# A change to a kernel

A Trainium2 kernel in Tile. Each change is traced through the code before it is run; then its result is given, and at the end why.

## The inputs

From the reference program:

~~~python
D_MODEL = 2048
BATCH = 1
SEQ = 256
DEPTH = 1
GRID_W = 64
EPS = 1e-6
ROPE_THETA = 10000.0
DA_HEADS = 4
DA_HEAD_DIM = 128
DA_WIDTH = DA_HEADS * 2 * DA_HEAD_DIM
Q_BLOCK = 128
NA_HEADS = 8
NA_HEAD_DIM = 128
NA_WIDTH = NA_HEADS * NA_HEAD_DIM
NA_KH_MAX = 8
NA_KW = 16
D_FF = 4 * D_MODEL
N_BRANCHES = 2
IN_SPLITS = [DA_WIDTH, DA_WIDTH, DA_WIDTH, NA_WIDTH, NA_WIDTH, NA_WIDTH, N_BRANCHES * D_MODEL]
IN_COLS = sum(IN_SPLITS)
PE_DIM = 256
MIX_WIDTH = D_MODEL
ML_WIDTH = MIX_WIDTH // 2
ML_HEADS = 4
ML_DV = ML_WIDTH // ML_HEADS
ML_DQK = ML_DV // 2
ML_QK = ML_HEADS * ML_DQK
ML_CONV = 4
ML_CHUNK = 64
HG_WIDTH = MIX_WIDTH - ML_WIDTH
HG_EXPAND = 128
HG_HEADS = HG_WIDTH // HG_EXPAND
HG_DV = HG_WIDTH // HG_HEADS
HG_FDIM = HG_HEADS * HG_EXPAND
HG_CHUNK = 64
SPLIT_SIZES = (ML_QK, ML_QK, ML_WIDTH, ML_WIDTH, ML_WIDTH, ML_HEADS, ML_HEADS,
               HG_FDIM, HG_FDIM, HG_WIDTH, HG_WIDTH)
IN_COLS_2 = sum(SPLIT_SIZES)
_drawn_inputs = setup_inputs
def setup_inputs(seed=0):
    out = dict(first_inputs(seed))
    for name, value in second_inputs(seed + 1).items():
        if name != "x":
            out[name + "_2"] = value
    return out
def setup_inputs(seed=0):
    import zlib
    import numpy as np
    out = dict(_drawn_inputs(seed))
    spreads = {}
    factors = {'na_rpb': 3.279,
     'conv_b_2': 8.0,
     'ml_b_i_2': 64.0,
     'ml_norm_w_2': 8.0,
     'hg_lb_2': 3.043,
     'hg_norm_w_2': 5.051,
     'pe_norm_w_2': 40.51}
    for name, (base, spread) in spreads.items():
        noise = np.random.default_rng([zlib.crc32(name.encode()), seed]).standard_normal(out[name].shape)
        drawn = base * np.exp(spread * noise) if base else spread * noise
        out[name] = __import__('jax').numpy.asarray(drawn.astype(out[name].dtype))
    for name, factor in factors.items():
        out[name] = (out[name] * factor).astype(out[name].dtype)
    return out
~~~

## The kernel

This version passes the check below.

~~~python
import math
from contextlib import ExitStack
import numpy as np
import concourse.bass as bass
import concourse.tile as tile
from concourse import mybir
F32 = mybir.dt.float32
F32R = mybir.dt.float32r
I8 = mybir.dt.int8
I32 = mybir.dt.int32
AF = mybir.ActivationFunctionType
ALU = mybir.AluOpType
AX = mybir.AxisListType
P = 128
T = 256
D = 2048
EPS = 1e-6
SCALE = 128.0 ** -0.5
LAMBDA_INIT = 0.8 - 0.6 * math.exp(0.0)
NEG = -1e30
C_MIX, C_MLP, C_N2, C_PE = 0, 16, 32, 48
C_SUB, C_LAM, C_CW, C_CB, C_LB, C_BIF = 64, 66, 70, 102, 110, 126
C_ML = 134
NCOL = 150
K_ID, K_ONE = 0, 128
NCONST = 256
K_WIN, K_ROPE = 0, 64
NCONST_A = 64 + 2 * T
K_U, K_TRI = 0, 128
NCONST_C = 384
class Acts:
    def __init__(self):
        self.tiles = []
    def both(self, kt):
        return self.tiles[kt // 2][:, kt % 2, :, :].rearrange("p s t -> p (s t)")
    def hi(self, kt, t=None):
        x = self.tiles[kt // 2][:, kt % 2, 0, :]
        return x if t is None else x[:, t * P : (t + 1) * P]
    def lo(self, kt, t=None):
        x = self.tiles[kt // 2][:, kt % 2, 1, :]
        return x if t is None else x[:, t * P : (t + 1) * P]
def body(nc, tc, a, tap=lambda n, x: None):
    with ExitStack() as ctx:
        _body(ctx, nc, tc, a, tap)
def _body(ctx, nc, tc, a, tap):
    V, S, G, TE = nc.vector, nc.scalar, nc.gpsimd, nc.tensor
    def pool(name, bufs=1, psum=False, stack=ctx):
        kw = {"space": bass.MemoryType.PSUM} if psum else {}
        return stack.enter_context(tc.tile_pool(name=name, bufs=bufs, **kw))
    cpool = pool("const")
    rawp = pool("raw", 3)
    wp = pool("wsplit", 4)
    actp = pool("act", 16)
    mmp = pool("mm", 4, True)
    tpp = pool("tp", 2, True)
    atp = pool("at", 2, True)
    uid = [0]
    def nm(s):
        uid[0] += 1
        return f"{s}_{uid[0]}"
    def ps_mm():
        return mmp.tile([P, 512], F32, tag="mm", name=nm("mm"))
    def ps_tp():
        return tpp.tile([P, 512], F32, tag="tp", name=nm("tp"))
    def ps_at():
        return atp.tile([P, 512], F32, tag="at", name=nm("at"))
    def act2():
        return actp.tile([P, 2, 2, T], F32R, tag="act", name=nm("act"))
    def split_w(r):
        wh = wp.tile([P, 1024], F32R, tag="wh", name=nm("wh"))
        wl = wp.tile([P, 1024], F32R, tag="wl", name=nm("wl"))
        S.activation(wh, r, AF.Copy)
        V.tensor_tensor(wl, r, wh.bitcast(F32), ALU.subtract)
        return wh, wl
    def load_unit(src):
        raw = rawp.tile([P, 2048], F32, tag="raw", name=nm("raw"))
        nc.sync.dma_start(raw, src)
        parts = []
        for h in range(2):
            parts.append(split_w(raw[:, h * 1024 : (h + 1) * 1024]))
        return parts
    pending = []
    def flush():
        while pending:
            pending.pop(0)()
    def panel(src, acts, nunits, lead=1):
        ps = [ps_mm(), ps_mm()]
        nk = nunits * 4
        def step(t, kt, parts):
            k = kt % 4
            wh, wl = (w[:, (k % 2) * 512 : (k % 2 + 1) * 512] for w in parts[k // 2])
            h, l = acts.hi(kt, t), acts.lo(kt, t)
            TE.matmul(ps[t], h, wh, start=(kt == 0), stop=False)
            TE.matmul(ps[t], h, wl, start=False, stop=False)
            TE.matmul(ps[t], l, wh, start=False, stop=(kt == nk - 1))
        last = []
        for u in range(nunits):
            parts = load_unit(src[u])
            if u >= nunits - lead:
                last.append((u, parts))
                continue
            for kt in range(4 * u, 4 * u + 4):
                for t in range(2):
                    step(t, kt, parts)
            if u == 0:
                flush()
        for t in range(2):
            for u, parts in last:
                for kt in range(4 * u, 4 * u + 4):
                    step(t, kt, parts)
        return ps
    def chunk_mm(ps, parts, acts, nk, w0=0):
        for kt in range(nk):
            i = w0 + kt
            wh, wl = (w[:, (i % 8) * P : (i % 8 + 1) * P] for w in parts[i // 8])
            if kt == nk - 1:
                TE.matmul(ps[:, 0:T], wl, acts.hi(kt), start=False, stop=False)
                TE.matmul(ps, wh, acts.both(kt), start=False, stop=True)
            else:
                TE.matmul(ps, wh, acts.both(kt), start=(kt == 0), stop=False)
                TE.matmul(ps[:, 0:T], wl, acts.hi(kt), start=False, stop=False)
    def chunk(src, acts):
        parts = load_unit(src)
        ps = ps_mm()
        chunk_mm(ps, parts, acts, 16)
        flush()
        return ps
    def halves(out, ps, lo):
        S.activation(lo, ps[:, T : 2 * T], AF.Copy)
        V.tensor_tensor(out, ps[:, 0:T], lo, ALU.add)
    cst = cpool.tile([P, NCONST], F32, name="cst")
    cols = cpool.tile([P, NCOL], F32, name="cols")
    eps = cpool.tile([P, 1], F32, name="eps")
    one1 = cpool.tile([P, 1], F32, name="one1")
    V.memset(eps, EPS)
    V.memset(one1, 1.0)
    ident = cst[:, K_ID : K_ID + P]
    ones = cst[:, K_ONE : K_ONE + P]
    def col(i):
        return cols[:, i : i + 1]
    small_n = [0]
    def small(w):
        return cpool.tile([P, w], F32, name=nm("s"))
    def rstd(ss, n, dim):
        sd = small(n)
        S.activation(sd, ss, AF.Sqrt, bias=eps, scale=1.0 / dim)
        r = small(n)
        V.reciprocal(r, sd)
        return r
    def load_sqrt(after):
        S.activation(small(1), after, AF.Sqrt)
    def split(acts, kt, src, colscale=None):
        n = src.shape[1]
        if kt // 2 == len(acts.tiles):
            acts.tiles.append(act2())
        tl = acts.tiles[kt // 2]
        if colscale is None:
            h, l = (tl[:, kt % 2 : kt % 2 + n, s, :] for s in range(2))
            S.activation(h, src, AF.Copy)
            V.tensor_tensor(l, src, h.bitcast(F32), ALU.subtract)
        else:
            for i in range(n):
                h, l = acts.hi(kt + i), acts.lo(kt + i)
                S.activation(h, src[:, i, :], AF.Copy, scale=colscale(kt + i))
                V.scalar_tensor_tensor(l, src[:, i, :], colscale(kt + i), h.bitcast(F32), ALU.mult, ALU.subtract)
    def split_T(acts, kt0, n, src, colscale=None):
        for k in range(0, n, 2):
            tp = ps_tp().rearrange("p (k t) -> p k t", t=T)
            for i in range(2):
                for t in range(2):
                    TE.transpose(tp[:, i, t * P : (t + 1) * P], src(t)[:, (k + i) * P : (k + i + 1) * P], ident)
            split(acts, kt0 + k, tp, colscale)
    def row_of(r, dst):
        ps = ps_tp()
        for t in range(2):
            dg = cpool.tile([P, P], F32, tag="diag", name=nm("diag"))
            V.tensor_scalar(dg, ident, r[:, t : t + 1], None, ALU.mult)
            TE.matmul(ps[:, t * P : (t + 1) * P], ones, dg, start=True, stop=True)
        S.activation(dst, ps[:, 0:T], AF.Copy)
    def sumsq(src, accum, junk, scale=1.0):
        S.activation(junk, src, AF.Square, scale=scale, accum_out=accum)
    xn = Acts()
    stackA = ExitStack()
    gA = pool("gA", 12, stack=stackA)
    tA = pool("tA", 1, stack=stackA)
    def g4A(shape, dt=F32):
        return gA.tile(shape, dt, tag="g4", name=nm("g4"))
    def z2(shape=(P, 512), tag="z", bufs=3, p=None):
        return (p or tA).tile(list(shape), F32, tag=tag, name=nm(tag), bufs=bufs)
    def later(tile_, src, after):
        G.tensor_copy(tile_[0:1, 0:1], after)
        nc.gpsimd.dma_start(tile_, src)
    cols0 = tA.tile([P, 16], F32, name="cols0")
    nc.gpsimd.dma_start(cols0, a["cols"][:, C_MIX : C_MIX + 16])
    S.activation(small(1), one1, AF.Copy)
    xts, raws = [], []
    for g in range(8):
        if g % 2 == 0:
            xts.append(g4A([P, 4, T]))
            raws.append(rawp.tile([P, 2048], F32, tag="raw", name=nm("raw")))
        n = 2 if g == 0 else 1
        for j in range(n):
            k0, k1 = 2 * g + 2 * j // n, 2 * g + 2 * (j + 1) // n
            nc.sync.dma_start(xts[-1][:, k0 % 4 : k0 % 4 + k1 - k0, :], a["xT"][:, k0:k1, :])
            sl = slice(j * 1024 // n, (j + 1) * 1024 // n)
            nc.sync.dma_start(raws[-1][:, g % 2 * 1024 : (g % 2 + 1) * 1024][:, sl], a["w_0"][g][:, sl])
    warm = ps_at()
    zero = tA.tile([P, 512], F32, name="zero", tag="junk", bufs=1)
    V.memset(zero, 0.0)
    for i in range(2):
        TE.matmul(warm, zero[:, 0:P], zero, start=True, stop=True)
    first = [ps_mm() for _ in range(3)] + [ps_at()]
    for g in range(8):
        xn.tiles.append(act2())
        raw = raws[g // 2][:, g % 2 * 1024 : (g % 2 + 1) * 1024]
        wh = wp.tile([P, 1024], F32R, tag="wh", name=nm("wh"))
        wl = wp.tile([P, 1024], F32R, tag="wl", name=nm("wl"))
        n = 2 if g == 0 else 1
        for j in range(2):
            kt = 2 * g + j
            c, h, x = cols0[:, kt : kt + 1], xn.hi(kt), xts[g // 2][:, kt % 4, :]
            S.activation(h, x, AF.Copy, scale=c)
            V.scalar_tensor_tensor(xn.lo(kt), x, c, h.bitcast(F32), ALU.mult, ALU.subtract)
            if j < n:
                sl = slice(j * 1024 // n, (j + 1) * 1024 // n)
                S.activation(wh[:, sl], raw[:, sl], AF.Copy)
                V.tensor_tensor(wl[:, sl], raw[:, sl], wh[:, sl].bitcast(F32), ALU.subtract)
        def mm(j, c, part):
            kt = 2 * g + j
            sl = slice((4 * j + c) * P, (4 * j + c + 1) * P)
            if part == 0:
                TE.matmul(first[c], wh[:, sl], xn.both(kt), start=(kt == 0), stop=(kt == 15))
            else:
                TE.matmul(first[c][:, 0:T], wl[:, sl], xn.hi(kt), start=False, stop=False)
        if g < 7:
            for j in range(2):
                for part in range(2):
                    for c in range(4):
                        mm(j, c, part)
        else:
            for c in range(4):
                for j, part in ((0, 0), (0, 1), (1, 1), (1, 0)):
                    mm(j, c, part)
        if g == 1:
            there = xn.hi(2 * g)[0:1, 0:1].bitcast(F32)
            cstA = tA.tile([P, NCONST_A], F32, name="cstA")
            later(cstA, a["constsA"], there)
    rope_q = cstA[:, K_ROPE : K_ROPE + 2 * T].rearrange("p (s t) -> p s t", t=T)
    def rope_chunk(ps, dst, tabs):
        z, sw, lo = (z2([P, T], "z") for _ in range(3))
        halves(z, ps, lo)
        for i in range(2):
            S.activation(sw[64 * i : 64 * i + 64], z[64 - 64 * i : 128 - 64 * i], AF.Copy)
        G.tensor_tensor(sw, sw, tabs[:, 1, :], ALU.mult)
        V.tensor_tensor(z, z, tabs[:, 0, :], ALU.mult)
        V.tensor_tensor(dst, z, sw, ALU.add)
    w_q = a["w_q"]
    qaT = [g4A([P, 4, T]) for _ in range(2)]
    for c in range(8):
        rope_chunk(first[c] if c < 4 else chunk(w_q[c - 4], xn), qaT[c // 4][:, c % 4, :], rope_q)
    later(cols, a["cols"], qaT[0][0:1, 0, 0:1])
    later(cst, a["consts"], qaT[0][0:1, 0, 0:1])
    ss1 = small(8)
    for i in range(4):
        xp = g4A([P, 2, 512])
        G.tensor_copy(xp[0:1, 0, 0:1], qaT[0][0:1, 0, 0:1])
        nc.sync.dma_start(xp, a["x"][:, :, i * 512 : (i + 1) * 512])
        for t in range(2):
            sumsq(xp[:, t, :], ss1[:, t * 4 + i : t * 4 + i + 1], z2([P, 512], "junk", 1))
    ss1r = small(2)
    V.tensor_reduce(ss1r, ss1.rearrange("p (t i) -> p t i", i=4), AX.X, ALU.add)
    r1 = rstd(ss1r, 2, D)
    r1s = small(2)
    V.tensor_scalar(r1s, r1, SCALE, None, ALU.mult)
    w_k = [chunk(w_q[4 + c], xn) for c in range(2)]
    r1row = tA.tile([P, T], F32, name="r1row")
    row_of(r1, r1row)
    rope_k = tA.tile([P, 2, T], F32, name="rope_k")
    G.tensor_tensor(rope_k, rope_q, r1row.unsqueeze(1).to_broadcast([P, 2, T]), ALU.mult)
    lam_pr = small(2)
    V.tensor_tensor(lam_pr, cols[:, C_LAM : C_LAM + 2], cols[:, C_LAM + 2 : C_LAM + 4], ALU.mult)
    lam_ps = ps_at()
    TE.matmul(lam_ps[:, 0:2], ones, lam_pr, start=True, stop=True)
    lam_e = small(2)
    S.activation(lam_e, lam_ps[:, 0:2], AF.Exp)
    neglam = small(1)
    V.tensor_scalar(neglam, lam_e[:, 1:2], lam_e[:, 0:1], LAMBDA_INIT, ALU.subtract, ALU.subtract)
    def v_panels(src, acts, r, alloc):
        vt = [alloc([P, 1024]) for _ in range(2)]
        for p in range(2):
            ps = panel(src[p], acts, 4)
            for t in range(2):
                S.activation(vt[t][:, p * 512 : (p + 1) * 512], ps[t], AF.Copy, scale=r[:, t : t + 1])
        return vt
    kaT = [g4A([P, 4, T]) for _ in range(2)]
    for c in range(8):
        rope_chunk(w_k[c] if c < 2 else chunk(w_q[4 + c], xn), kaT[c // 4][:, c % 4, :], rope_k)
    w_v = a["w_v"]
    va = v_panels(w_v[0:2], xn, r1, g4A)
    oa = Acts()
    ss_a = small(8)
    o_raw = [g4A([P, 2, 2, T]) for _ in range(2)]
    for h in range(4):
        pT_ps = ps_tp().rearrange("p (k t) -> p k t", t=T)
        for q in range(2):
            sc = ps_at().rearrange("p (c k) -> p c k", k=T)
            for c in range(2):
                i = (2 * h + c) % 4
                TE.matmul(sc[:, c, :], qaT[h // 2][:, i, q * P : (q + 1) * P], kaT[h // 2][:, i, :], start=True, stop=True)
            nmx = small(2)
            V.tensor_reduce(nmx, sc, AX.X, ALU.max, negate=True)
            V.tensor_scalar(nmx, nmx, r1s[:, q : q + 1], None, ALU.mult)
            e = z2([P, 2, T], "e", 2)
            sm = small(2)
            for c in range(2):
                S.activation(e[:, c, :], sc[:, c, :], AF.Exp, bias=nmx[:, c : c + 1], scale=r1s[:, q : q + 1], accum_out=sm[:, c : c + 1])
            rs = small(2)
            V.reciprocal(rs, sm)
            c1 = small(1)
            V.tensor_tensor(c1, rs[:, 1:2], neglam, ALU.mult)
            V.tensor_scalar(e[:, 0, :], e[:, 0, :], rs[:, 0:1], None, ALU.mult)
            pr = z2([P, T], "p", 2)
            V.scalar_tensor_tensor(pr, e[:, 1, :], c1, e[:, 0, :], ALU.mult, ALU.add)
            for k in range(2):
                TE.transpose(pT_ps[:, k, q * P : (q + 1) * P], pr[:, k * P : (k + 1) * P], ident)
        pT = z2([P, 2, T], "pT", 2)
        S.activation(pT, pT_ps, AF.Copy)
        o_ps = ps_at().rearrange("p (q v) -> p q v", v=T)
        for q in range(2):
            for k in range(2):
                TE.matmul(o_ps[:, q, :], pT[:, k, q * P : (q + 1) * P], va[k][:, h * T : (h + 1) * T], start=(k == 0), stop=(k == 1))
        S.activation(o_raw[h // 2][:, h % 2, :, :], o_ps, AF.Copy)
        for q in range(2):
            sumsq(o_raw[h // 2][:, h % 2, q, :], ss_a[:, 2 * h + q : 2 * h + q + 1], z2([P, T], "p", 2))
    rs_a = rstd(ss_a, 8, T)
    for h in range(4):
        on_t = []
        for q in range(2):
            z = z2([P, T], "p", 2)
            V.tensor_scalar(z, o_raw[h // 2][:, h % 2, q, :], rs_a[:, 2 * h + q : 2 * h + q + 1], 1.0 - LAMBDA_INIT, ALU.mult, ALU.mult)
            on_t.append(z)
        split_T(oa, 2 * h, 2, lambda t: on_t[t], lambda kt: col(C_SUB + kt % 2))
    qnT = [g4A([P, 4, T]) for _ in range(2)]
    knT = [g4A([P, 4, T]) for _ in range(2)]
    for c in range(8):
        halves(qnT[c // 4][:, c % 4, :], chunk(w_q[12 + c], xn), z2([P, T], "z"))
    for c in range(8):
        d = knT[c // 4][:, c % 4, :]
        halves(d, chunk(w_q[20 + c], xn), z2([P, T], "z"))
        G.tensor_tensor(d, d, r1row, ALU.mult)
    vn = v_panels(w_v[2:4], xn, r1, g4A)
    on = Acts()
    win = cstA[:, K_WIN : K_WIN + 64]
    bias = None
    for h in range(8):
        if h % 4 == 0:
            bias = tA.tile([P, 24, 64], F32, tag="bias", name=nm("bias"), bufs=1)
            G.tensor_copy(bias[0:1, 0, 0:1], qaT[1][0:1, 3, 0:1] if h == 0 else qnT[1][0:1, 3, 0:1])
            nc.gpsimd.dma_start(bias, a["rpb"][:, 6 * h : 6 * h + 24, :])
            G.tensor_tensor(bias, bias, win.unsqueeze(1).to_broadcast([P, 24, 64]), ALU.add)
        sc = ps_at().rearrange("p (q k) -> p q k", k=T)
        for q in range(2):
            TE.matmul(sc[:, q, :], qnT[h // 4][:, h % 4, q * P : (q + 1) * P], knT[h // 4][:, h % 4, :], start=True, stop=True)
        s2 = z2([P, 2, T], "e", 2)
        for q in range(2):
            u0 = 6 * (h % 4) + 2 - 2 * q
            V.scalar_tensor_tensor(
                s2[:, q, :], sc[:, q, :], r1s[:, q : q + 1], bias[:, u0 : u0 + 4, :].rearrange("p u c -> p (u c)"),
                ALU.mult, ALU.add,
            )
        nmx = small(2)
        V.tensor_reduce(nmx, s2, AX.X, ALU.max, negate=True)
        sm = small(2)
        for q in range(2):
            S.activation(s2[:, q, :], s2[:, q, :], AF.Exp, bias=nmx[:, q : q + 1], accum_out=sm[:, q : q + 1])
        rs = small(2)
        V.reciprocal(rs, sm)
        pT_ps = ps_tp().rearrange("p (k t) -> p k t", t=T)
        for q in range(2):
            V.tensor_scalar(s2[:, q, :], s2[:, q, :], rs[:, q : q + 1], None, ALU.mult)
            for k in range(2):
                TE.transpose(pT_ps[:, k, q * P : (q + 1) * P], s2[:, q, k * P : (k + 1) * P], ident)
        pT = z2([P, 2, T], "pT", 2)
        S.activation(pT, pT_ps, AF.Copy)
        o_ps = ps_at()[:, 0:T]
        for k in range(2):
            TE.matmul(o_ps, vn[k][:, h * P : (h + 1) * P], pT[:, k, :], start=(k == 0), stop=(k == 1))
        split(on, h, o_ps.unsqueeze(1))
    gates = [g4A([P, 4, T]) for _ in range(8)]
    for c in range(32):
        g = gates[c // 4][:, c % 4, :]
        halves(g, chunk(w_q[28 + c], xn), z2([P, T], "z"))
        G.tensor_tensor(g, g, r1row, ALU.mult)
        S.activation(g, g, AF.Sigmoid)
    mixed = Acts()
    for c in range(16):
        parts = load_unit(a["w_br"][c])
        ps = [ps_mm(), ps_mm()]
        for b, acts in enumerate((oa, on)):
            g = gates[4 * b + c // 4][:, c % 4, :]
            z, lo = z2([P, T], "zm", 4), z2([P, T], "z")
            chunk_mm(ps[b], parts, acts, 8, 8 * b)
            halves(z, ps[b], lo)
            G.tensor_tensor(g, g, z, ALU.mult)
        ga, gb = gates[c // 4][:, c % 4, :], gates[4 + c // 4][:, c % 4, :]
        V.tensor_tensor(ga, ga, gb, ALU.add)
        split(mixed, c, ga.unsqueeze(1))
    stackA.close()
    resp = pool("res")
    ee = [resp.tile([P, D], F32, name=f"ee{t}") for t in range(2)]
    res = [resp.tile([P, D], F32, name=f"res{t}") for t in range(2)]
    stackB = ExitStack()
    accp = pool("acc", 1, stack=stackB)
    tB = pool("tB", 1, stack=stackB)
    wrow = accp.tile([P, D], F32, name="wrow")
    yw = [accp.tile([P, D], F32, name=f"yw{t}") for t in range(2)]
    for t in range(2):
        nc.gpsimd.dma_start(res[t], a["x"][:, t, :])
    nc.gpsimd.dma_start(wrow, a["rows"][0:1, 0:D].to_broadcast([P, D]))
    pT = accp.tile([P, 2, T], F32, name="pT")
    nc.gpsimd.dma_start(pT, a["pT"])
    pa = Acts()
    pa.tiles.append(accp.tile([P, 2, 2, T], F32R, name="pa"))
    split(pa, 0, pT)
    def embed(u):
        parts = load_unit(a["w_pe"][u])
        for c in range(2):
            ps = [ps_at(), ps_at()] if c == 0 else [ps_mm(), ps_mm()]
            for k in range(2):
                wh, wl = (w[:, c * 512 : (c + 1) * 512] for w in parts[k])
                for t in range(2):
                    h, l = pa.hi(k, t), pa.lo(k, t)
                    TE.matmul(ps[t], h, wh, start=(k == 0), stop=False)
                    TE.matmul(ps[t], h, wl, start=False, stop=False)
                    TE.matmul(ps[t], l, wh, start=False, stop=(k == 1))
            for t in range(2):
                o = (2 * u + c) * 512
                pending.append(lambda t=t, o=o, p=ps[t]: S.activation(ee[t][:, o : o + 512], p, AF.Copy))
    def post_norm(acts, cbase, ss, more=None):
        ssn = small(8)
        for t in range(2):
            s2 = small(1)
            V.tensor_reduce(s2, ss[:, 4 * t : 4 * t + 4], AX.X, ALU.add)
            r = rstd(s2, 1, D)
            if more is not None:
                V.tensor_tensor(r, r, more[:, t : t + 1], ALU.mult)
            for p in range(4):
                sl = slice(p * 512, (p + 1) * 512)
                V.scalar_tensor_tensor(res[t][:, sl], yw[t][:, sl], r, res[t][:, sl], ALU.mult, ALU.add)
        for p in range(4):
            sl = slice(p * 512, (p + 1) * 512)
            split_T(acts, 4 * p, 4, lambda t: res[t][:, sl], lambda kt: col(cbase + kt))
            if p == 0:
                flush()
        for p in range(4):
            sl = slice(p * 512, (p + 1) * 512)
            for t in range(2):
                sumsq(res[t][:, sl], ssn[:, t * 4 + p : t * 4 + p + 1], z2([P, 512], "junk", 1, tB))
        s2n = small(2)
        V.tensor_reduce(s2n, ssn.rearrange("p (t i) -> p t i", i=4), AX.X, ALU.add)
        return rstd(s2n, 2, D)
    ss_y = small(8)
    for p in range(4):
        sl = slice(p * 512, (p + 1) * 512)
        ps = panel(a["w_out"][p], mixed, 4, 2 if p == 3 else 1)
        for t in range(2):
            if p == 3:
                load_sqrt(ss_y[:, t * 4 + 2 : t * 4 + 3])
            sumsq(ps[t], ss_y[:, t * 4 + p : t * 4 + p + 1], z2([P, 512], "junk", 1, tB))
            V.tensor_tensor(yw[t][:, sl], ps[t], wrow[:, sl], ALU.mult)
    embed(0)
    h2 = Acts()
    r2 = post_norm(h2, C_MLP, ss_y)
    nc.gpsimd.dma_start(wrow, a["rows"][0:1, D : 2 * D].to_broadcast([P, D]))
    r2q = small(2)
    V.tensor_tensor(r2q, r2, r2, ALU.mult)
    ss_d = small(8)
    for qt in range(4):
        u = Acts()
        for c in range(16):
            ps = chunk(a["w_up"][16 * qt + c], h2)
            z, lo = z2([P, T], "zu", 4, tB), z2([P, T], "z", 3, tB)
            halves(z, ps, lo)
            V.scalar_tensor_tensor(z, z, 0.0, z, ALU.max, ALU.mult)
            split(u, c, z.unsqueeze(1))
        for p in range(4):
            sl = slice(p * 512, (p + 1) * 512)
            ps = panel(a["w_down"][qt * 4 + p], u, 4, 2 if qt == 3 and p == 3 else 1)
            for t in range(2):
                if qt == 3 and p == 3:
                    load_sqrt(ss_d[:, t * 4 + 2 : t * 4 + 3])
                if qt == 0:
                    S.activation(yw[t][:, sl], ps[t], AF.Copy)
                else:
                    V.tensor_tensor(yw[t][:, sl], yw[t][:, sl], ps[t], ALU.add)
                if qt == 3:
                    sumsq(yw[t][:, sl], ss_d[:, t * 4 + p : t * 4 + p + 1], z2([P, 512], "junk", 1, tB), r2q[:, t : t + 1])
                    G.tensor_tensor(yw[t][:, sl], yw[t][:, sl], wrow[:, sl], ALU.mult)
    embed(1)
    u2 = Acts()
    r3 = post_norm(u2, C_N2, ss_d, r2q)
    stackB.close()
    stackC = ExitStack()
    gC = pool("gC", 7, stack=stackC)
    tC = pool("tC", 1, stack=stackC)
    def g4C(shape, dt=F32):
        return gC.tile(shape, dt, tag="g4", name=nm("g4"))
    def zC(shape=(P, 512), tag="z", bufs=2):
        return tC.tile(list(shape), F32, tag=tag, name=nm(tag), bufs=bufs)
    w_in2 = a["w_in2"]
    cstC = tC.tile([P, NCONST_C], F32, name="cstC")
    nc.gpsimd.dma_start(cstC, a["constsC"])
    lmask = tC.tile([P, 8, P], I8, name="lmask")
    lmask4 = g4C([P, 8, P], I32)
    nc.gpsimd.dma_start(lmask4, a["lmask"])
    G.tensor_copy(lmask, lmask4)
    lmax = small(8)
    V.tensor_tensor(lmax, cols[:, C_LB : C_LB + 8], cols[:, C_LB + 8 : C_LB + 16], ALU.max)
    le = small(16)
    for i in range(2):
        V.tensor_tensor(le[:, 8 * i : 8 * i + 8], cols[:, C_LB + 8 * i : C_LB + 8 * i + 8], lmax, ALU.subtract)
    S.activation(le, le, AF.Exp)
    lb, omlb = small(8), small(8)
    lsum = small(8)
    V.tensor_tensor(lsum, le[:, 0:8], le[:, 8:16], ALU.add)
    V.reciprocal(lsum, lsum)
    V.tensor_tensor(lb, le[:, 0:8], lsum, ALU.mult)
    V.tensor_scalar(omlb, lb, -1.0, 1.0, ALU.mult, ALU.add)
    r3row = tC.tile([P, T], F32, name="r3row")
    row_of(r3, r3row)
    w_q2 = a["w_q2"]
    hi_v = v_panels(w_in2[0:2], u2, r3, lambda s: actp.tile(s, F32, tag="act", name=nm("hi")))
    o_hg = []
    ss_h = small(16)
    def hgrn_group(g):
        f, kk, q = g4C([P, 4, T]), g4C([P, 4, T]), g4C([P, 4, T])
        for i in range(4):
            h = 4 * g + i
            z = zC([P, T], "zf", 2)
            halves(z, chunk(w_q2[8 * g + i], u2), zC([P, T], "zl", 1))
            G.tensor_tensor(z, z, r3row, ALU.mult)
            S.activation(f[:, i, :], z, AF.Sigmoid)
            S.activation(kk[:, i, :], z, AF.Sigmoid, scale=-1.0)
            V.tensor_scalar(f[:, i, :], f[:, i, :], omlb[:, h : h + 1], lb[:, h : h + 1], ALU.mult, ALU.add)
            V.tensor_scalar(kk[:, i, :], kk[:, i, :], omlb[:, h : h + 1], None, ALU.mult)
        for i in range(4):
            halves(q[:, i, :], chunk(w_q2[8 * g + 4 + i], u2), zC([P, T], "zl", 1))
        A = tC.tile([P, 3, 4, P], F32, tag="A", name=nm("A"), bufs=1)
        G.memset(A[:, 0:2], 0.0)
        def level(l):
            for blk in range(2):
                bs = slice(blk * P, (blk + 1) * P)
                ps = ps_at().rearrange("p (h t) -> p h t", t=P)
                for h in range(4):
                    TE.matmul(ps[:, h, :], kk[:, h, bs], q[:, h, bs], start=True, stop=True)
                V.copy_predicated(A[:, blk], lmask[:, l, :].unsqueeze(1).to_broadcast([P, 4, P]), ps)
        level(7)
        V.tensor_tensor(q, q, f, ALU.mult)
        tot = f.rearrange("p h t -> p (h t)")
        for l in range(7):
            b = 1 << l
            n = 1024 // (2 * b)
            level(l)
            qv = q.rearrange("p h t -> p (h t)").rearrange("p (n two b) -> p n two b", two=2, b=b)
            kv = kk.rearrange("p h t -> p (h t)").rearrange("p (n two b) -> p n two b", two=2, b=b)
            tv = tot.rearrange("p (n two) -> p n two", two=2)
            tl = tv[:, :, 0:1].to_broadcast([P, n, b])
            tr = tv[:, :, 1:2].to_broadcast([P, n, b])
            V.tensor_tensor(qv[:, :, 1, :], qv[:, :, 1, :], tl, ALU.mult)
            V.tensor_tensor(kv[:, :, 0, :], kv[:, :, 0, :], tr, ALU.mult)
            if l < 6:
                nt = zC([P, 512 >> (l % 2)], f"tot{l % 2}", 1)[:, 0:n]
                V.tensor_tensor(nt, tv[:, :, 0], tv[:, :, 1], ALU.mult)
                tot = nt
        ps = ps_at().rearrange("p (h t) -> p h t", t=P)
        for h in range(4):
            TE.matmul(ps[:, h, :], kk[:, h, 0:P], q[:, h, P:T], start=True, stop=True)
        S.activation(A[:, 2], ps, AF.Copy)
        o = g4C([P, 2, 512])
        for t in range(2):
            ps = ps_at()
            for h in range(4):
                hs = slice((4 * g + h) * P, (4 * g + h + 1) * P)
                po = ps[:, h * P : (h + 1) * P]
                if t == 0:
                    TE.matmul(po, A[:, 0, h, :], hi_v[0][:, hs], start=True, stop=True)
                else:
                    TE.matmul(po, A[:, 2, h, :], hi_v[0][:, hs], start=True, stop=False)
                    TE.matmul(po, A[:, 1, h, :], hi_v[1][:, hs], start=False, stop=True)
            S.activation(o[:, t, :], ps, AF.Copy, scale=r3[:, t : t + 1])
            sq = zC()
            G.tensor_tensor(sq, o[:, t, :], o[:, t, :], ALU.mult)
            V.tensor_reduce(
                ss_h[:, t * 8 + 4 * g : t * 8 + 4 * g + 4], sq.rearrange("p (h v) -> p h v", v=P), AX.X, ALU.add
            )
        o_hg.append(o)
    hgrn_group(0)
    hgrn_group(1)
    cq = [g4C([P, 4, T]) for _ in range(2)]
    for p in range(2):
        cin = g4C([P, 4, T + 3])
        G.memset(cin[:, :, 0:3], 0.0)
        for i in range(4):
            c = 4 * p + i
            z = zC([P, T], "zf", 2)
            halves(z, chunk(w_q2[16 + c], u2), zC([P, T], "zl", 1))
            G.tensor_tensor(cin[:, i, 3 : 3 + T], z, r3row, ALU.mult)
            d = cq[p][:, i, :]
            V.tensor_scalar(d, cin[:, i, 0:T], col(C_CW + c * 4), col(C_CB + c), ALU.mult, ALU.add)
            for k in range(1, 4):
                V.scalar_tensor_tensor(d, cin[:, i, k : k + T], col(C_CW + c * 4 + k), d, ALU.mult, ALU.add)
        for i in range(2):
            sg = zC()
            dv = cq[p][:, 2 * i : 2 * i + 2, :].rearrange("p h t -> p (h t)")
            S.activation(sg, dv, AF.Sigmoid)
            G.tensor_tensor(dv, dv, sg, ALU.mult)
    qT, kT = cq
    gw = zC()[:, 0:128]
    gwh = tC.tile([P, 128], F32R, name="gwh")
    gwl = tC.tile([P, 128], F32R, name="gwl")
    nc.gpsimd.dma_start(gw, a["w_if"])
    S.activation(gwh, gw, AF.Copy)
    V.tensor_tensor(gwl, gw, gwh.bitcast(F32), ALU.subtract)
    gps = ps_at()
    gate = tC.tile([P, 2, 8], F32, name="gate")
    for kt in range(16):
        wh, wl = gwh[:, kt * 8 : kt * 8 + 8], gwl[:, kt * 8 : kt * 8 + 8]
        if kt == 15:
            TE.matmul(gps[0:8, 0:T], wl, u2.hi(kt), start=False, stop=False)
            TE.matmul(gps[0:8, :], wh, u2.both(kt), start=False, stop=True)
        else:
            TE.matmul(gps[0:8, :], wh, u2.both(kt), start=(kt == 0), stop=False)
            TE.matmul(gps[0:8, 0:T], wl, u2.hi(kt), start=False, stop=False)
    grow = zC().rearrange("p (s t) -> p s t", t=T)[0:8]
    S.activation(grow[:, 1, :], gps[0:8, T : 2 * T], AF.Copy)
    V.tensor_tensor(grow[:, 0, :], gps[0:8, 0:T], grow[:, 1, :], ALU.add)
    gtp = ps_tp()
    for t in range(2):
        TE.transpose(gtp[:, t * 8 : t * 8 + 8], grow[:, 0, t * P : (t + 1) * P], ident[0:8, 0:8])
        V.scalar_tensor_tensor(
            gate[:, t, :], gtp[:, t * 8 : t * 8 + 8], r3[:, t : t + 1], cols[:, C_BIF : C_BIF + 8], ALU.mult, ALU.add
        )
    fpre = gate[:, :, 4:8]
    ipre = gate[:, :, 0:4]
    def s8(n="s8"):
        return cpool.tile([P, 2, 4], F32, name=nm(n))
    ab, lf, mn = s8(), s8(), s8()
    S.activation(ab, fpre, AF.Abs)
    S.activation(ab, ab, AF.Exp, scale=-1.0)
    S.activation(ab, ab, AF.Ln, bias=one1)
    V.tensor_scalar(mn, fpre, 0.0, None, ALU.min)
    V.tensor_tensor(lf, mn, ab, ALU.subtract)
    Bp = ps_at()
    U = cstC[:, K_U : K_U + P]
    TE.matmul(Bp[:, 0:4], U, lf[:, 0, :], start=True, stop=True)
    TE.matmul(Bp[:, 4:8], ones, lf[:, 0, :], start=True, stop=False)
    TE.matmul(Bp[:, 4:8], U, lf[:, 1, :], start=False, stop=True)
    Bc, aj = s8(), s8()
    V.tensor_copy(Bc, Bp[:, 0:8].rearrange("p (t h) -> p t h", h=4))
    V.tensor_tensor(aj, ipre, Bc, ALU.subtract)
    rp = ps_at()
    for t in range(2):
        TE.transpose(rp[0:4, t * P : (t + 1) * P], aj[:, t, :], ident)
    mrows = g4C([4, 2 * (P + T) + T])
    rows = [mrows[:, i * (P + T) : (i + 1) * (P + T)] for i in range(2)]
    for i in range(2):
        G.memset(rows[i][:, 0:P], -3.0e38)
    V.tensor_copy(rows[0][:, P:], rp[0:4, 0:T])
    for i in range(8):
        s = 1 << i
        src, dst = rows[i % 2], rows[(i + 1) % 2]
        V.tensor_tensor(dst[:, P:], src[:, P:], src[:, P - s : P + T - s], ALU.max)
    mrow = mrows[:, 2 * (P + T) :]
    V.tensor_scalar(mrow, rows[0][:, P:], 0.0, None, ALU.max)
    mp = ps_at()
    for t in range(2):
        TE.transpose(mp[:, t * 4 : t * 4 + 4], mrow[:, t * P : (t + 1) * P], ident[0:4, 0:4])
    fl = s8()
    V.tensor_tensor(fl, mp[:, 0:8].rearrange("p (t h) -> p t h", h=4), Bc, ALU.add)
    S.activation(fl, fl, AF.Exp, scale=-1.0)
    vx = [g4C([P, 4, 257]) for _ in range(2)]
    for t in range(2):
        G.memset(vx[t][:, :, 256:257], 1.0)
    for p in range(2):
        ps = panel(w_in2[2 + p], u2, 4)
        for t in range(2):
            S.activation(
                vx[t][:, 2 * p : 2 * p + 2, 0:256], ps[t].rearrange("p (h v) -> p h v", v=256), AF.Copy,
                scale=r3[:, t : t + 1],
            )
    num = [actp.tile([P, 1024], F32, tag="act", name=nm("num")) for _ in range(2)]
    dm, ss_m = s8(), s8()
    tri2 = cstC[:, K_TRI : K_TRI + T]
    for h in range(4):
        mb = ps_tp()[:, 0:T]
        TE.matmul(mb, ident[0:4, h : h + 1].to_broadcast([4, P]), mrow, start=True, stop=True)
        sp = ps_at()
        TE.matmul(sp[:, 0:T], kT[:, h, 0:P], qT[:, h, :], start=True, stop=True)
        TE.matmul(sp[:, T : T + P], kT[:, h, P:T], qT[:, h, P:T], start=True, stop=True)
        e = zC()
        V.tensor_tensor(e[:, 0:T], tri2, mb, ALU.subtract)
        V.tensor_tensor(e[:, T : T + P], tri2[:, 0:P], mb[:, P:T], ALU.subtract)
        S.activation(e[:, 0:T], e[:, 0:T], AF.Exp, bias=aj[:, 0, h : h + 1])
        S.activation(e[:, T : T + P], e[:, T : T + P], AF.Exp, bias=aj[:, 1, h : h + 1])
        V.scalar_tensor_tensor(e[:, 0 : T + P], sp[:, 0 : T + P], SCALE, e[:, 0 : T + P], ALU.mult, ALU.mult)
        for t in range(2):
            np_ = ps_at()[:, 0:257]
            if t == 0:
                TE.matmul(np_, e[:, 0:P], vx[0][:, h, :], start=True, stop=True)
            else:
                TE.matmul(np_, e[:, P:T], vx[0][:, h, :], start=True, stop=False)
                TE.matmul(np_, e[:, T : T + P], vx[1][:, h, :], start=False, stop=True)
            S.activation(num[t][:, h * 256 : (h + 1) * 256], np_[:, 0:256], AF.Copy)
            S.activation(dm[:, t, h : h + 1], np_[:, 256:257], AF.Abs)
            sumsq(num[t][:, h * 256 : (h + 1) * 256], ss_m[:, t, h : h + 1], zC([P, 256], "zl", 1))
    V.tensor_tensor(dm, dm, fl, ALU.max)
    V.tensor_tensor(dm, dm, dm, ALU.mult)
    V.tensor_scalar(dm, dm, EPS * 256.0, None, ALU.mult)
    V.tensor_tensor(ss_m, ss_m, dm, ALU.add)
    sd = s8()
    S.activation(sd, ss_m, AF.Sqrt, scale=1.0 / 256.0)
    rm = s8()
    V.reciprocal(rm, sd)
    rh = rstd(ss_h, 16, P)
    y = Acts()
    so = [actp.tile([P, 1024], F32, tag="act", name=nm("so")) for _ in range(2)]
    for p in range(2):
        ps = panel(w_in2[4 + p], u2, 4)
        sl = slice(p * 512, (p + 1) * 512)
        for t in range(2):
            S.activation(so[t][:, sl], ps[t], AF.Sigmoid, scale=r3[:, t : t + 1])
    for p in range(2):
        ps = panel(w_in2[6 + p], u2, 4)
        sl = slice(p * 512, (p + 1) * 512)
        for t in range(2):
            sz = zC()
            S.activation(sz, ps[t], AF.Sigmoid, scale=r3[:, t : t + 1])
            V.scalar_tensor_tensor(sz, ps[t], r3[:, t : t + 1], sz, ALU.mult, ALU.mult)
            G.tensor_tensor(so[t][:, sl], so[t][:, sl], sz, ALU.mult)
            for h in (2 * p, 2 * p + 1):
                hs = slice(h * 256, (h + 1) * 256)
                V.scalar_tensor_tensor(so[t][:, hs], num[t][:, hs], rm[:, t, h : h + 1], so[t][:, hs], ALU.mult, ALU.mult)
        pending.append(lambda p=p, sl=sl: split_T(y, 4 * p, 4, lambda t: so[t][:, sl], lambda kt: col(C_ML + kt)))
    for g in range(2):
        o = o_hg[g]
        for t in range(2):
            ov = o[:, t, :].rearrange("p (h v) -> p h v", v=P)
            rb = rh[:, t * 8 + 4 * g : t * 8 + 4 * g + 4].unsqueeze(2).to_broadcast([P, 4, P])
            G.tensor_tensor(ov, ov, rb, ALU.mult)
    for p in range(2):
        ps = panel(w_in2[8 + p], u2, 4)
        o = o_hg[p]
        for t in range(2):
            sg = zC()
            S.activation(sg, ps[t], AF.Sigmoid, scale=r3[:, t : t + 1])
            V.scalar_tensor_tensor(sg, ps[t], r3[:, t : t + 1], sg, ALU.mult, ALU.mult)
            V.tensor_tensor(o[:, t, :], o[:, t, :], sg, ALU.mult)
        pending.append(lambda p=p, o=o: split_T(y, 8 + 4 * p, 4, lambda t: o[:, t, :], lambda kt: col(C_ML + kt)))
    flush()
    stackC.close()
    stackD = ExitStack()
    eD = pool("eD", 1, stack=stackD)
    tD = pool("tD", 1, stack=stackD)
    wfin = eD.tile([P, D], F32, name="wfin")
    nc.gpsimd.dma_start(wfin, a["rows"][0:1, 2 * D : 3 * D].to_broadcast([P, D]))
    h3 = Acts()
    ss4 = small(8)
    for p in range(4):
        sl = slice(p * 512, (p + 1) * 512)
        ps = panel(a["w_out2"][p], y, 4)
        for t in range(2):
            V.tensor_tensor(res[t][:, sl], res[t][:, sl], ps[t], ALU.add)
        pending.append(lambda p=p, sl=sl: split_T(h3, 4 * p, 4, lambda t: res[t][:, sl], lambda kt: col(C_PE + kt)))
        for t in range(2):
            sumsq(res[t][:, sl], ss4[:, t * 4 + p : t * 4 + p + 1], z2([P, 512], "junk", 1, tD))
    s24 = small(2)
    V.tensor_reduce(s24, ss4.rearrange("p (t i) -> p t i", i=4), AX.X, ALU.add)
    r4 = rstd(s24, 2, D)
    flush()
    ss5 = small(16)
    def gate_in(p, t, i, ps):
        sl = slice(p * 512 + i * T, p * 512 + (i + 1) * T)
        g = z2([P, T], p=tD, tag="g", bufs=6)
        S.activation(g, ps[:, i * T : (i + 1) * T], AF.Sigmoid, scale=r4[:, t : t + 1])
        if p == 3 and i == 1:
            load_sqrt(g[:, 0:1])
        gated = z2([P, T], p=tD, tag="g", bufs=6)
        V.tensor_tensor(gated, g, ee[t][:, sl], ALU.mult)
        V.tensor_tensor(res[t][:, sl], res[t][:, sl], gated, ALU.add)
        sumsq(res[t][:, sl], ss5[:, t * 8 + 2 * p + i : t * 8 + 2 * p + i + 1], z2([P, T], "junk", 1, tD))
        if not (p == 3 and t == 1):
            G.tensor_tensor(res[t][:, sl], res[t][:, sl], wfin[:, sl], ALU.mult)
    def finish(t):
        s25 = small(1)
        V.tensor_reduce(s25, ss5[:, t * 8 : t * 8 + 8], AX.X, ALU.add)
        r5 = rstd(s25, 1, D)
        if t == 0:
            S.activation(small(1), r5, AF.Sigmoid)
        sl = [slice(p * 512, (p + 1) * 512) for p in range(4)]
        out = a["out"][:, t, :]
        if t == 0:
            for p in range(4):
                V.tensor_scalar(res[t][:, sl[p]], res[t][:, sl[p]], r5, None, ALU.mult)
            nc.sync.dma_start(out, res[t])
        else:
            for p in range(2):
                S.activation(res[t][:, sl[p]], res[t][:, sl[p]], AF.Copy, scale=r5)
                nc.scalar.dma_start(out[:, sl[p]], res[t][:, sl[p]])
            V.tensor_scalar(res[t][:, sl[2]], res[t][:, sl[2]], r5, None, ALU.mult)
            nc.sync.dma_start(out[:, sl[2]], res[t][:, sl[2]])
            V.scalar_tensor_tensor(res[t][:, sl[3]], res[t][:, sl[3]], r5, wfin[:, sl[3]], ALU.mult, ALU.mult)
            nc.sync.dma_start(out[:, sl[3]], res[t][:, sl[3]])
    for p in range(4):
        ps = panel(a["w_pg"][p], h3, 4, 2 if p == 3 else 1)
        for t in range(2):
            for i in range(2):
                gate_in(p, t, i, ps[t])
            if p == 3:
                finish(t)
    stackD.close()
def _pack(w, kper=4, cols=512):
    k, c = w.shape
    w = w.reshape(k // (P * kper), kper, P, c // cols, cols).transpose(3, 0, 2, 1, 4)
    return np.ascontiguousarray(w).reshape(c // cols, k // (P * kper), P, kper * cols)
def _packc(w):
    k, c = w.shape
    w = w.reshape(k // P, P, c // P, P).transpose(2, 1, 0, 3)
    return np.ascontiguousarray(w).reshape(c // P, P, k)
def _consts():
    f = np.float32
    j = np.arange(P)[:, None]
    t = np.arange(P)[None, :]
    c = np.zeros((P, NCONST), f)
    c[:, K_ID : K_ID + P] = np.eye(P)
    c[:, K_ONE : K_ONE + P] = 1.0
    ca = np.zeros((P, NCONST_A), f)
    q = np.arange(P)[:, None] % 64
    k = np.arange(64)[None, :]
    start = np.clip(q - 8, 0, 48)
    ca[:, K_WIN : K_WIN + 64] = np.where((k >= start) & (k < start + 16), 0.0, NEG)
    inv = f(1.0) / (f(10000.0) ** (np.arange(0, 128, 2, dtype=f) / f(128)))
    ang = np.arange(T, dtype=f)[:, None] * inv[None, :].astype(f)
    ca[:, K_ROPE : K_ROPE + T] = np.tile(np.cos(ang).T, (2, 1))
    ca[:, K_ROPE + T : K_ROPE + 2 * T] = np.concatenate([-np.sin(ang).T, np.sin(ang).T])
    cc = np.zeros((P, NCONST_C), f)
    cc[:, K_U : K_U + P] = j <= t
    cc[:, K_TRI : K_TRI + P] = np.where(j > t, NEG, 0.0)
    m = np.zeros((P, 8, P), np.int32)
    for l in range(7):
        m[:, l] = ((t >> l) & 1 == 1) & ((t >> l) == (j >> l) + 1)
    m[:, 7] = j == t
    return c, ca, cc, m
def prep(i):
    f = lambda n: np.asarray(i[n])
    d = {}
    x = f("x")[0]
    d["x"] = np.ascontiguousarray(x.reshape(2, P, D).transpose(1, 0, 2))
    d["xT"] = np.ascontiguousarray(x.reshape(T, 16, P).transpose(2, 1, 0))
    w1 = f("w_in")[0]
    d["w_0"] = np.ascontiguousarray(w1[:, 0:512].reshape(8, 2, P, 512).transpose(0, 2, 1, 3)).reshape(8, P, 1024)
    d["w_q"] = np.concatenate([_packc(w1[:, s:e]) for s, e in ((512, 2048), (3072, 5120), (6144, 10240))])
    d["w_v"] = np.concatenate([_pack(w1[:, s:e]) for s, e in ((2048, 3072), (5120, 6144))])
    d["w_br"] = np.concatenate([_packc(f("w_branch_a")[0]), _packc(f("w_branch_b")[0])], axis=2)
    d["w_out"] = _pack(f("w_out")[0])
    d["w_up"] = _packc(f("w_up")[0])
    wd = f("w_down")[0]
    d["w_down"] = np.concatenate([_pack(wd[q * 2048 : (q + 1) * 2048]) for q in range(4)])
    w2 = f("w_in_2")[0]
    o = np.cumsum([0, 512, 512, 1024, 1024, 1024, 4, 4, 1024, 1024, 1024, 1024])
    mq, mv, mo, mz = o[0], o[2], o[3], o[4]
    hq, hf, hi, hg = o[7], o[8], o[9], o[10]
    sec = [(hf, 512), (hq, 512), (hf + 512, 512), (hq + 512, 512), (mq, 1024)]
    d["w_q2"] = np.concatenate([_packc(w2[:, s : s + n]) for s, n in sec])
    d["w_in2"] = np.concatenate([_pack(w2[:, s : s + 1024]) for s in (hi, mv, mo, mz, hg)])
    d["w_if"] = np.ascontiguousarray(w2[:, o[5] : o[7]].reshape(16, P, 8).transpose(1, 0, 2)).reshape(P, 128)
    d["w_out2"] = _pack(f("w_out_2")[0])
    d["w_pg"] = _pack(f("w_pg_2")[0])
    d["w_pe"] = _pack(f("w_pe_2")[0], 2, 1024)[:, 0]
    d["pT"] = np.ascontiguousarray(f("p_2")[0, 0].reshape(T, 2, P).transpose(2, 1, 0))
    cc = lambda v: v.reshape(-1, P).T
    cw = f("conv_w_2")[0].reshape(4, 8, P).transpose(2, 1, 0).reshape(P, 32)
    d["cols"] = np.ascontiguousarray(np.concatenate([
        cc(f("norm_mix_pre")[0]), cc(f("norm_mlp_pre")[0]), cc(f("norm_w_2")[0]), cc(f("pe_norm_w_2")[0]),
        cc(f("subln_w")[0]), cc(f("lam_q1")[0]), cc(f("lam_q2")[0]), cc(f("lam_k1")[0]), cc(f("lam_k2")[0]),
        cw, cc(f("conv_b_2")[0]), cc(f("hg_lb_2")[0]), cc(f("hg_lb_2")[1]),
        np.tile(f("ml_b_i_2"), (P, 1)), np.tile(f("ml_b_f_2"), (P, 1)),
        cc(f("ml_norm_w_2")[0]), cc(f("hg_norm_w_2")[0]),
    ], axis=1))
    d["rows"] = np.concatenate([
        f("norm_mix_post")[0], f("norm_mlp_post")[0], f("final_norm_w_2"),
    ])[None, :]
    rp = f("na_rpb")[0]
    s = (np.arange(P) // 64)[:, None, None]
    c = (np.arange(P) % 64)[:, None, None]
    u = np.arange(6)[None, :, None]
    k = np.arange(64)[None, None, :]
    dr = u - 2 - s + 7
    dc = np.clip(k - c + 15, 0, 30)
    b = rp[:, dr, dc]
    d["rpb"] = np.ascontiguousarray(b.transpose(1, 0, 2, 3)).reshape(P, 48, 64)
    d["consts"], d["constsA"], d["constsC"], d["lmask"] = _consts()
    return d
def kernel(**inputs):
    import concourse.bacc as bacc
    from concourse.bass_utils import run_bass_kernel_spmd
    arrays = prep(inputs)
    nc = bacc.Bacc("TRN2", target_bir_lowering=False, num_devices=1)
    aps = {n: nc.dram_tensor(f"in_{n}", v.shape, mybir.dt.from_np(v.dtype), kind="ExternalInput").ap() for n, v in arrays.items()}
    aps["out"] = nc.dram_tensor("out_0", (P, 2, D), F32, kind="ExternalOutput").ap()
    with tile.TileContext(nc) as tc:
        body(nc, tc, aps)
    r = run_bass_kernel_spmd(nc, [{f"in_{n}": v for n, v in arrays.items()}], core_ids=[0])
    out = np.asarray(r.results[0]["out_0"])
    return np.ascontiguousarray(out.transpose(1, 0, 2)).reshape(1, T, D)
~~~

## The check

Each version is built for the chip and then run in the instruction-level simulator with its race detector on. The run must end, and the outputs must be finite and agree with the reference within bounds. A version can fail by a data race, a semaphore race, a deadlock, NaN or inf, wrong values, a read of memory that it has not written, or a refusal by the build. The simulator fills memory that was never written with NaN and refuses most reads of bytes that still belong to an earlier tile. Tile gives a tile its slot at its first write; tiles of one tag take their slots in the order in which the code first writes them, while other ready work may be reordered; a deadlock over slots is found when the kernel is built. The race detector takes semaphore waits and drains, with what follows from them, as order. Queue order serves between TensorE's matmuls and transposes, except in the row-tile case below; on another engine it does not order a compute instruction's write after an earlier compute instruction's read, whatever the distance. It also counts as data races, when nothing orders them, two engines on one PSUM bank and 32-partition quadrant, reads included; two matmuls from different row tiles of one tiling mode into one bank and quadrant; and two Pool instructions in which different Q7 cores both read or both write the same 16 partitions, the cores being counted from each operand's start partition. A wait on an engine's compute instruction covers its earlier compute instructions. Most reads of SBUF or PSUM bytes last written under another tensor's name are refused, padding included.

## Change 1, to the kernel above

~~~diff
--- before.py
+++ after.py
@@ -170,12 +170,12 @@
                 for t in range(2):
                     TE.transpose(tp[:, i, t * P : (t + 1) * P], src(t)[:, (k + i) * P : (k + i + 1) * P], ident)
             split(acts, kt0 + k, tp, colscale)
-    def row_of(r, dst):
+    def row_of(r, dst, dg):
         ps = ps_tp()
         for t in range(2):
-            dg = cpool.tile([P, P], F32, tag="diag", name=nm("diag"))
-            V.tensor_scalar(dg, ident, r[:, t : t + 1], None, ALU.mult)
-            TE.matmul(ps[:, t * P : (t + 1) * P], ones, dg, start=True, stop=True)
+            V.tensor_scalar(dg[:, t * P : (t + 1) * P], ident, r[:, t : t + 1], None, ALU.mult)
+        for t in range(2):
+            TE.matmul(ps[:, t * P : (t + 1) * P], ones, dg[:, t * P : (t + 1) * P], start=True, stop=True)
         S.activation(dst, ps[:, 0:T], AF.Copy)
     def sumsq(src, accum, junk, scale=1.0):
         S.activation(junk, src, AF.Square, scale=scale, accum_out=accum)
@@ -272,9 +272,9 @@
     r1 = rstd(ss1r, 2, D)
     r1s = small(2)
     V.tensor_scalar(r1s, r1, SCALE, None, ALU.mult)
-    w_k = [chunk(w_q[4 + c], xn) for c in range(2)]
+    w_k = [chunk(w_q[4 + c], xn) for c in range(3)]
     r1row = tA.tile([P, T], F32, name="r1row")
-    row_of(r1, r1row)
+    row_of(r1, r1row, z2([P, 512], "junk", 1))
     rope_k = tA.tile([P, 2, T], F32, name="rope_k")
     G.tensor_tensor(rope_k, rope_q, r1row.unsqueeze(1).to_broadcast([P, 2, T]), ALU.mult)
     lam_pr = small(2)
@@ -294,7 +294,7 @@
         return vt
     kaT = [g4A([P, 4, T]) for _ in range(2)]
     for c in range(8):
-        rope_chunk(w_k[c] if c < 2 else chunk(w_q[4 + c], xn), kaT[c // 4][:, c % 4, :], rope_k)
+        rope_chunk(w_k[c] if c < 3 else chunk(w_q[4 + c], xn), kaT[c // 4][:, c % 4, :], rope_k)
     w_v = a["w_v"]
     va = v_panels(w_v[0:2], xn, r1, g4A)
     oa = Acts()
@@ -526,8 +526,15 @@
     V.reciprocal(lsum, lsum)
     V.tensor_tensor(lb, le[:, 0:8], lsum, ALU.mult)
     V.tensor_scalar(omlb, lb, -1.0, 1.0, ALU.mult, ALU.add)
+    gw = zC()[:, 0:128]
+    gwp = tC.tile([P, 256], F32R, name="gwp")
+    nc.gpsimd.dma_start(gw, a["w_if"])
+    gw4 = gw.rearrange("p (b c) -> p b c", c=32)
+    gh, gl = (gwp.rearrange("p (b s c) -> p b s c", s=2, c=32)[:, :, i, :] for i in range(2))
+    S.activation(gh, gw4, AF.Copy)
+    V.tensor_tensor(gl, gw4, gh.bitcast(F32), ALU.subtract)
     r3row = tC.tile([P, T], F32, name="r3row")
-    row_of(r3, r3row)
+    row_of(r3, r3row, zC())
     w_q2 = a["w_q2"]
     hi_v = v_panels(w_in2[0:2], u2, r3, lambda s: actp.tile(s, F32, tag="act", name=nm("hi")))
     o_hg = []
@@ -615,31 +622,20 @@
             S.activation(sg, dv, AF.Sigmoid)
             G.tensor_tensor(dv, dv, sg, ALU.mult)
     qT, kT = cq
-    gw = zC()[:, 0:128]
-    gwh = tC.tile([P, 128], F32R, name="gwh")
-    gwl = tC.tile([P, 128], F32R, name="gwl")
-    nc.gpsimd.dma_start(gw, a["w_if"])
-    S.activation(gwh, gw, AF.Copy)
-    V.tensor_tensor(gwl, gw, gwh.bitcast(F32), ALU.subtract)
     gps = ps_at()
     gate = tC.tile([P, 2, 8], F32, name="gate")
     for kt in range(16):
-        wh, wl = gwh[:, kt * 8 : kt * 8 + 8], gwl[:, kt * 8 : kt * 8 + 8]
-        if kt == 15:
-            TE.matmul(gps[0:8, 0:T], wl, u2.hi(kt), start=False, stop=False)
-            TE.matmul(gps[0:8, :], wh, u2.both(kt), start=False, stop=True)
-        else:
-            TE.matmul(gps[0:8, :], wh, u2.both(kt), start=(kt == 0), stop=False)
-            TE.matmul(gps[0:8, 0:T], wl, u2.hi(kt), start=False, stop=False)
-    grow = zC().rearrange("p (s t) -> p s t", t=T)[0:8]
-    S.activation(grow[:, 1, :], gps[0:8, T : 2 * T], AF.Copy)
-    V.tensor_tensor(grow[:, 0, :], gps[0:8, 0:T], grow[:, 1, :], ALU.add)
+        c0 = kt // 4 * 64 + kt % 4 * 8
+        TE.matmul(gps[0:40, :], gwp[:, c0 : c0 + 40], u2.both(kt), start=(kt == 0), stop=(kt == 15))
+    grow = zC()[0:40]
+    S.activation(grow, gps[0:40, :], AF.Copy)
     gtp = ps_tp()
     for t in range(2):
-        TE.transpose(gtp[:, t * 8 : t * 8 + 8], grow[:, 0, t * P : (t + 1) * P], ident[0:8, 0:8])
-        V.scalar_tensor_tensor(
-            gate[:, t, :], gtp[:, t * 8 : t * 8 + 8], r3[:, t : t + 1], cols[:, C_BIF : C_BIF + 8], ALU.mult, ALU.add
-        )
+        o = gtp[:, t * 8 : t * 8 + 8]
+        for i, (p0, c0) in enumerate(((0, 0), (0, T), (32, 0))):
+            rows = slice(p0, p0 + 8)
+            TE.matmul(o, grow[rows, c0 + t * P : c0 + (t + 1) * P], ident[rows, rows], start=(i == 0), stop=(i == 2))
+        V.scalar_tensor_tensor(gate[:, t, :], o, r3[:, t : t + 1], cols[:, C_BIF : C_BIF + 8], ALU.mult, ALU.add)
     fpre = gate[:, :, 4:8]
     ipre = gate[:, :, 0:4]
     def s8(n="s8"):
~~~

### Trace

1. Hunks in order.
- `row_of`: takes a caller's tile `dg`; both DVE writes go to columns 0:128 and 128:256, then both matmuls write `ps_tp()`. The `diag` tag is gone.
- `w_k` holds three `mm` PSUM tiles (pool `mm`, 4 slots); `row_of(r1, ...)` uses tag `junk` in `tA` (1 slot).
- The `kaT` loop uses `w_k[c]` for `c < 3`.
- The `gw` load and split move before `r3row`; new `gwp` [128, 256] F32R; `row_of(r3, ...)` uses `zC()` (tag `z`, 2 slots).
- Gate block: one matmul per kt into `gps[0:40, :]`; `grow` is `zC()[0:40]`; each transpose becomes three accumulating matmuls into `gtp[:, t*8 : t*8+8]`.

2. `row_of` with `junk`. Does the single slot free in time? Earlier `junk` tiles are `zero` (read by the two warm matmuls) and eight `sumsq` outputs, written by ScalarE and never read. The new tile is first written by `V.tensor_scalar(dg[:, 0:128], ident, r[:, 0:1], ...)`, which needs `r1`, and `r1` follows all eight `sumsq`. The matmuls read `dg[:, 0:128]` and `dg[:, 128:256]`, exactly the written columns; 256:512 are never read. Both matmuls use row tile 0 with K = 128, `start=True`, disjoint columns, no accumulation. `S.activation(dst, ps[:, 0:T])` reads what they wrote. Values equal the old form.

3. `mm` slots. Can three held tiles block? `first[0:3]` take three slots and are released by `rope_chunk` for c = 0..2. Chunks for c = 4..7 each release after `halves`. `w_k[0..2]` then take three of four slots. Their release needs only `halves(z, ps, lo)`, which needs `z` slots (3 per `rope_chunk`, `bufs=3`); `z` and `sw` are held until `rope_k` exists. `rope_k` needs `r1row`, which uses `tp` and `junk`, not `mm` or `z`. `lam_ps` uses `at`. The chunk for c = 3 takes the fourth slot; c = 4 waits for `w_k[0]`, released by its `halves`. No cycle forms. Indices: `w_k[c]` is `w_q[4 + c]` for c = 0, 1, 2, and the loop loads `w_q[7..11]` for c = 3..7, so all eight key chunks appear once.

4. Tag `z` in `tC` (2 slots). Order of first writes: `gw` (DMA), then `dg` of `row_of(r3)`, then the `sq` tiles. `gw` is released after `S.activation(gh, gw4)` and the subtract; `dg` after its two matmuls. Neither waits on a later `z` tile. Space: `gwp` is 1024 bytes, equal to `gwh` plus `gwl`; `diag` frees 512 bytes. No growth.

5. `gwp` layout. `gwp` viewed as (b=4, s=2, c=32): column b*64 + s*32 + c. `gh` fills s = 0 and `gl` fills s = 1, together all 256 columns, both written under the name `gwp` before the gate matmuls. `gw` column kt*8 + j falls in block b = kt//4 at c = (kt%4)*8 + j. The reads: kt = 0 gives c0 = 0, columns 0:40, hi at 0:8 and lo at 32:40. kt = 5 gives c0 = 72, columns 72:112, hi at 72:80, lo at 104:112 = 64+32+8. kt = 15 gives c0 = 216, columns 216:256, in bounds, lo at 248:256 = 192+32+24. Output rows 0:8 hold hi weights and rows 32:40 lo weights; rows 8:32 hold finite products that nothing uses.

6. The `gps` group. Every matmul writes `gps[0:40, 0:512]`, one bank, quadrants 0 and 1, K = 128 from partition 0, with `start` only at kt = 0. One row tile, so queue order serves. `S.activation(grow, gps[0:40, :])` reads only written partitions. Operands are F32R on both sides, N = 512 fits one bank.

7. Values of the three matmuls. For t = 0: i = 0 reads `grow[0:8, 0:128]` (wh·hi), i = 1 `grow[0:8, 256:384]` (wh·lo), i = 2 `grow[32:40, 0:128]` (wl·hi). For t = 1 the columns are 128:256, 384:512, 128:256. `ident[32:40, 32:40]` is an 8×8 identity on partitions 32..39, the same start partition as `grow[32:40]`. The sum is the old three-term product, transposed to [128, 8]. At t = 1, `start=True` clears the bank's bits, and the t = 0 group is complete by then in program order. The name `rows` is rebound later before its use. The arithmetic holds.

8. Are those three matmuls ordered against each other? The Trainium skill, "TensorE: Matmul & The Clock Gate", states that the row tile position follows the operands' start partition, and that K = 32 slices in distinct row groups run concurrently. All three have K = 8 and M = 128, so they share one tiling mode. i = 0 and i = 1 start at partition 0: row tile 0. i = 2 starts at partition 32: row tile 32. All three write `gtp[0:128, 0:8]` at t = 0: one bank, all four quadrants, the same bytes. The Trainium skill, "PSUM — Partial Sum Buffer", states that different row tiles may not access one bank at once, that software must synchronise them, and that such writes raise a collision or give silently wrong sums.

9. Which wait separates i = 1 from i = 2? The inputs are `grow` (one ScalarE write) and `ident` (an early DMA); a wait on those precedes i = 0 and orders nothing between matmuls. Between two TensorE instructions on one PSUM tile Tile gives queue order only, and the check accepts queue order except across row tiles. No instruction of another engine, drain or manual dependency lies inside the `for i, (p0, c0)` loop. The pair i = 1 and i = 2 at t = 0 is unordered in one bank and quadrant. The old transposes all started at partition 0, so the pair is new.

10. Remaining places. At t = 1, i = 0 (row tile 0) follows the DVE read of `gtp[:, 0:8]`, a same-bank pair of two engines that Tile serialises, which also orders it after i = 2 of t = 0. The pair i = 1, i = 2 recurs at t = 1. `V.scalar_tensor_tensor(gate[:, t, :], o, ...)` has one PSUM input and SBUF operands from partition 0, which is legal. The removed DVE add took only its wait on `gps` and `grow` with it.

11. Weighing. Steps 2 to 7 close on slots, bounds, written bytes and values; a build refusal of the partition-32 operands has no support, since 32 is a legal tile position. The unordered matmuls from row tiles 0 and 32 into `gtp` occur on every schedule, first at t = 0. The forecast is a data race in that PSUM bank.

Verdict before the run: it fails with a data race (chance of passing: 9 in 100).

### Result

The version failed with a data race.

~~~text
PsumBankConflict: PSUM bank conflict (core 0): PE WRITE(tp_2384_13660) and the earlier PE WRITE(tp_2384_13660) both use PSUM bank 4, partitions 0-31, and nothing orders them: the earlier instruction is PE instruction #8305 and engine PE is only synchronized with PE instructions through #8295. PSUM collision: two Tensor Engine matmuls from different row tiles (stationary operands at SBUF partitions 0 and 32, tiling mode 32x128) write the same PSUM bank quadrant (partitions 0-127 and 0-127) without ordering. The PE array runs different row tiles of one tiling mode concurrently; on trn2 this is NRT error 1004 (PSUM_COLLISION) at 4 or more fp32 columns per matmul and silently wrong sums at 1-2 columns.
Prior Instruction I-13662 :  PE Matmult out=[dt.float32@tp_2384_13660_set:[[512, 128], [1, 8]]] in=[dt.float32@cst_76_set:[[256, 8], [1, 8]], dt.float32@z_2383_13658_set+256:[[512, 8], [1, 128]]] start_tensor_calc=False stop_tensor_calc=False tile_size=(32, 128) tile_position=(0, 0) 
Current Instruction I-13663 :  PE Matmult out=[dt.float32@tp_2384_13660_set:[[512, 128], [1, 8]]] in=[dt.float32@cst_76_set+8224:[[256, 8], [1, 8]], dt.float32@z_2383_13658_set+16384:[[512, 8], [1, 128]]] start_tensor_calc=False stop_tensor_calc=True tile_size=(32, 128) tile_position=(32, 0)  update:S[PE_49]+=11
~~~

## Trying a fix

Steps 8 and 9 found this. I-13662 is `i = 1` with tile_position (0, 0), I-13663 is `i = 2` with (32, 0); both write `gtp` in PSUM bank 4. A repair must keep all three matmuls in one row tile, selecting the low rows through `ident` columns 32:40.

~~~diff
--- before.py
+++ after.py
@@ -634,6 +634,5 @@
         o = gtp[:, t * 8 : t * 8 + 8]
         for i, (p0, c0) in enumerate(((0, 0), (0, T), (32, 0))):
-            rows = slice(p0, p0 + 8)
-            TE.matmul(o, grow[rows, c0 + t * P : c0 + (t + 1) * P], ident[rows, rows], start=(i == 0), stop=(i == 2))
+            TE.matmul(o, grow[:, c0 + t * P : c0 + (t + 1) * P], ident[0:40, p0 : p0 + 8], start=(i == 0), stop=(i == 2))
         V.scalar_tensor_tensor(gate[:, t, :], o, r3[:, t : t + 1], cols[:, C_BIF : C_BIF + 8], ALU.mult, ALU.add)
     fpre = gate[:, :, 4:8]
~~~

All three operands pairs now start at partition 0 with K = 40, so one row tile serves and queue order suffices. `ident[0:40, 0:8]` picks rows 0:8 and `ident[0:40, 32:40]` picks rows 32:40. Rows 8:32 of `grow` are written, finite products that meet zeros. No slot or space changes. The remaining risk is a fault in the later code that the first stop hid, or in the final values; neither shows in the printed lines. Chance of passing: 91 in 100.

The patched version passed the check.

The pass confirms that three matmuls with K = 40 from partition 0 are accepted and give outputs within bounds; the patched version was not run on a chip. It cures the fault and adds no wait. It gives up the 8-row contraction and any overlap between row tiles. The cause's "A repair must keep all three matmuls in one row tile" is too strong: a real wait between them would also do. No other printed place needs mending.

## Why change 1 failed

The rule stands in the Trainium skill, "PSUM — Partial Sum Buffer": different row tiles must not write one bank and quadrant at once, and software must order them. Each matmul writes 8 fp32 columns, in the range of error 1004, so a chip would be harmed too (not run). Before the change, the transposes read `grow[0:8]` and `ident[0:8, 0:8]`, both from partition 0, so one row tile kept queue order sufficient.

The trace in hindsight. Steps 8 and 9 decided it: they named the pair i = 1 and i = 2 at t = 0. The column counts of step 5 (72:112, 104:112, 216:256, 248:256) recompute. Step 9 rested on Tile adding no wait between two TensorE writes, which the message bears out. The build accepted the partition-32 operands, as step 11 expected. The patched version keeps `row_of`, three `w_k` tiles, `gwp` and the `gps` group, so its pass supports steps 2 to 6 together in the simulator. It also keeps the three terms of step 7, with zeros added, and its outputs agree with the reference. The trace named no second fault, and none showed.

To carry over. When a change adds small-K matmuls that write one PSUM tile, list the start partition of each one's operands. If two differ within one tiling mode and share a bank and quadrant, queue order does not separate them: put a wait between them, give each row tile its own PSUM tile, or bring them into one row tile, for example by contracting the whole partition span against a selecting matrix.
